# A change to a kernel

A Trainium2 kernel in raw Bass. Each change is traced through the code before it is run; then its result is given, and at the end why.

## The inputs

From the reference program:

~~~python
D_MODEL = 1024
BATCH = 1
SEQ = 512
DEPTH = 2
HGRN_HEADS = 4
HGRN_KEY = 128
HGRN_VAL = 128
HGRN_KW = HGRN_HEADS * HGRN_KEY
HGRN_VW = HGRN_HEADS * HGRN_VAL
HGRN_CHUNK = 64
POOL_WINDOWS = (2, 4, 8, 16)
POOL_GROUP = 128
POOL_WIDTH = POOL_GROUP * len(POOL_WINDOWS)
FOX_HEADS = 16
FOX_HEAD_DIM = 64
FOX_WIDTH = FOX_HEADS * FOX_HEAD_DIM
FOX_BLOCK = 128
EVEN_IN = 2 * HGRN_KW + 2 * HGRN_VW + 2 * POOL_WIDTH
EVEN_MIX = HGRN_VW + POOL_WIDTH
ODD_IN = 4 * FOX_WIDTH + FOX_HEADS
N_EVEN = (DEPTH + 1) // 2
N_ODD = DEPTH // 2
EPS = 1e-6
N_MIXERS = 3
CHUNK = 64
D_FF = 2816
LN_EPS = 1e-5
NORM_EPS = 1e-6
DN_ALPHA = (2 * DEPTH) ** 0.25
DN_BETA = (8 * DEPTH) ** -0.25
GLA_HEADS = 4
GLA_DK = D_MODEL // (2 * GLA_HEADS)
GLA_DV = D_MODEL // GLA_HEADS
GLA_KEY = GLA_HEADS * GLA_DK
GLA_VAL = GLA_HEADS * GLA_DV
GLA_RANK = 16
GLA_TAU = 16.0
GLA_SPLITS = (GLA_KEY, GLA_KEY, GLA_VAL, GLA_VAL, GLA_RANK)
RET_HEADS = 4
RET_DK = D_MODEL // RET_HEADS
ROPE_BASE = 10000.0
def setup_inputs(seed=0):
    out = dict(first_inputs(seed))
    for name, value in second_inputs(seed + 1).items():
        if name != "x":
            out[name + "_2"] = value
    return out
def setup_inputs(seed=0):
    import zlib
    import numpy as np
    out = dict(_drawn_inputs(seed))
    spreads = {}
    factors = {'hgrn_lb': 6.727,
     'hgrn_onorm_g': 6.816,
     'pool_scale': 7.462,
     'fox_qnorm_g': 8.0,
     'fox_knorm_g': 8.0,
     'gla_b_gate_2': 6.227,
     'gla_norm_g_2': 8.0,
     'ret_norm_g_2': 8.0}
    for name, (base, spread) in spreads.items():
        noise = np.random.default_rng([zlib.crc32(name.encode()), seed]).standard_normal(out[name].shape)
        drawn = base * np.exp(spread * noise) if base else spread * noise
        out[name] = __import__('jax').numpy.asarray(drawn.astype(out[name].dtype))
    for name, factor in factors.items():
        out[name] = (out[name] * factor).astype(out[name].dtype)
    return out
~~~

## The kernel

This version passes the check below. Parts that the changes do not touch are left out, as marked.

~~~python
from collections import defaultdict
from contextlib import ExitStack, contextmanager
import numpy as np
import concourse.bass as bass
from concourse import mybir
F32 = mybir.dt.float32
F32R = mybir.dt.float32r
I32 = mybir.dt.int32
ALU = mybir.AluOpType
ACT = mybir.ActivationFunctionType
AX = mybir.AxisListType.X
P = 128
T = 512
NT = T // P
D = 1024
KD = D // P
# ... lines 17 to 19 left out
NH = 4
# ... lines 21 to 24 left out
ALPHA = 4.0 ** 0.25
NEG = -1e30
CREDIT = 512
LEVELS = (1, 2, 4, 8, 16, 32, 64)
def _columns():
    at, out = 0, {}
# ... lines 31 to 60 left out
    rope = np.stack([np.cos(ang), np.sin(ang)], axis=1).astype(np.float32)
# ... lines 62 to 67 left out
    def __init__(self, prog, value, loop):
        self.prog, self.value, self.loop = prog, value, loop
class Progress:
    def __init__(self, k, name, eng, inc=1, credit=0):
        self.k, self.name, self.eng, self.inc = k, name, eng, inc
        self.sem = k.sem("s_" + name)
        self.n = credit
        self.seen = {}
        k.progs.append(self)
    def wait(self, *tokens):
        for t in tokens:
            if isinstance(t, str):
                self.k.wait_noted(self, t)
            elif isinstance(t, (list, tuple)):
                self.wait(*t)
            elif t is not None:
                self.k.wait_token(self, t)
class Kernel:
    def __init__(self, nc, ctx, counts):
        self.nc, self.ctx, self.counts = nc, ctx, counts
        self.loop, self.progs, self.noted, self.found = None, [], {}, {}
    def sem(self, name):
        return self.ctx.enter_context(self.nc.semaphore(name))
    def wait_token(self, me, t):
        L = self.loop
        if L is not None and t.loop is L:
            key = (t.prog.name, L.name)
            if me.seen.get(key, -1) < t.value:
                me.seen[key] = t.value
# ... lines 97 to 105 stand in the diff
        if L is None or (got and got[0].loop is L):
            for t in got:
# ... lines 108 to 114 stand in the diff
                continue
            key = (prog, L.name, "last")
            if me.seen.get(key, -1) < off:
                me.seen[key] = off
# ... lines 119 to 142 stand in the diff
            yield i
            self.loop = None
        L.end()
        self.weights.end_loop(n, pieces)
class Loop:
    def __init__(self, k, name, n, pieces):
        self.k, self.name, self.n, self.pieces = k, name, n, pieces
        known = k.counts.get(name)
        self.dry = known is None
# ... lines 152 to 158 stand in the diff
        per = {p.name: p.n - self.start[p.name] for p in self.k.progs}
        last = {a: [(t.prog.name, t.value - self.start[t.prog.name]) for t in b]
# ... lines 161 to 167 stand in the diff
class Weights:
    def __init__(self, k, raw, hi, lo):
        self.k, self.raw, self.hi, self.lo = k, raw, hi, lo
        self.loaded = [k.sem(f"s_loaded{s}") for s in range(SLOTS)]
        self.rounded = [k.sem(f"s_rounded{s}") for s in range(SLOTS)]
        self.split = [k.sem(f"s_split{s}") for s in range(SLOTS)]
        for s in range(SLOTS):
            k.nc.vector.sem_inc(self.split[s], 1)
        self.n = {what: [0] * SLOTS for what in ("load", "convert", "use")}
    def number(self, what, s, k=1, plus=0):
        L, n = self.k.loop, self.n[what][s]
# ... lines 179 to 185 left out
    def load(self, s, halves):
# ... lines 187 to 189 left out
        for dst, src in halves:
            sp.dma_start(dst, src).then_inc(self.loaded[s], 16)
    def convert(self, s, gate=None):
# ... lines 193 to 196 left out
        else:
            nc.gpsimd.wait_ge(self.loaded[s], self.number("convert", s, k=32))
            po = k.prog("pool")
            po.wait("gate")
            raw = self.raw[:, s, :].rearrange("p (c n) -> p c n", n=D)
            ins = nc.gpsimd.tensor_tensor(raw, raw, gate.unsqueeze(1).broadcast_to((P, 2, D)), ALU.mult)
            ins.then_inc(po.sem, 1)
            po.n += 1
            k.prog("act").wait(Token(po, po.n, k.loop))
        k.prog("act").wait(f"used{s}")
        nc.scalar.activation(self.hi[:, s, :], self.raw[:, s, :], ACT.Copy).then_inc(self.rounded[s], 1)
# ... lines 208 to 212 left out
        self.k.nc.tensor.wait_ge(self.split[s], self.number("use", s, plus=1))
# ... lines 214 to 218 left out
def emit(nc, ctx, k, a):
    def sb(name, shape, dt=F32, c=ctx):
        return c.enter_context(nc.sbuf_tensor(name, shape, dt))
    psum = ctx.enter_context(nc.psum_tensor("psum", [P, 8, T], F32))
    bank = [psum[:, b, :] for b in range(8)]
    acc = sb("acc", [P, NT, D])
    h_hi, h_lo = sb("h_hi", [P, KD, T], F32R), sb("h_lo", [P, KD, T], F32R)
    w_raw = sb("w_raw", [P, SLOTS, PIECE])
    w_hi, w_lo = sb("w_hi", [P, SLOTS, PIECE], F32R), sb("w_lo", [P, SLOTS, PIECE], F32R)
    oh_hi, oh_lo = sb("oh_hi", [P, 2, T], F32R), sb("oh_lo", [P, 2, T], F32R)
# ... lines 229 to 237 stand in the diff
        return consts[:, at + lo:at + lo + (size - lo if n is None else n)]
    ident, ones = const("ident"), const("ones")
    PE = Progress(k, "pe", nc.tensor, credit=CREDIT)
    SC = Progress(k, "act", nc.scalar, credit=CREDIT)
    VE = Progress(k, "dve", nc.vector, credit=CREDIT)
    PO = Progress(k, "pool", nc.gpsimd, credit=CREDIT)
    SP = Progress(k, "sp", nc.sync)
    for e in (PE, SC, VE, PO):
        e.eng.sem_inc(e.sem, CREDIT)
    W = k.weights = Weights(k, w_raw, w_hi, w_lo)
    def do(e, ins, note=None):
        ins.then_inc(e.sem, e.inc)
        e.n += e.inc
        t = Token(e, e.n, k.loop)
        if note:
            k.noted[note] = [t]
        return t
    def note(name, *tokens):
        k.noted[name] = [t for t in tokens if t is not None]
    queues = {}
    def dma(name, out, in_, eng=None):
        if name not in queues:
            queues[name] = Progress(k, "dma_" + name, eng or nc.gpsimd, inc=16)
        q = queues[name]
        return do(q, q.eng.dma_start(out, in_))
    def act(out, in_, func, *waits, **kw):
        SC.wait(*waits)
        return do(SC, nc.scalar.activation(out, in_, func, **kw))
    def tt(out, x, y, op, *waits, e=VE):
        e.wait(*waits)
        return do(e, e.eng.tensor_tensor(out, x, y, op))
    def ts(out, x, s1, s2, op0, op1, *waits, e=VE):
        e.wait(*waits)
        if s2 is None:
            return do(e, e.eng.tensor_scalar(out, x, s1, None, op0))
        return do(e, e.eng.tensor_scalar(out, x, s1, s2, op0, op1))
    def stt(out, x, s, y, op0, op1, *waits):
        VE.wait(*waits)
        return do(VE, nc.vector.scalar_tensor_tensor(out, x, s, y, op0, op1))
    def recip(out, x, *waits):
        VE.wait(*waits)
        return do(VE, nc.vector.reciprocal(out, x))
    def enter_scratch():
        for e in (SC, VE, PO, PE):
            e.wait("scratch")
    def wait_apart(*tokens):
        VE.wait(*tokens, "spare")
        do(VE, nc.vector.memset(spare[:], 0.0), "spare")
    mult, add, sub = ALU.mult, ALU.add, ALU.subtract
# ... lines 287 to 290 left out
    def project(s, c, b, last=True):
        PE.wait(f"bank{b}", "h7")
        for kk in range(KD):
# ... lines 294 to 299 left out
    def project_steps(s, b0, b1):
        PE.wait(f"bank{b0}", f"bank{b1}")
        for kk in range(KD):
            PE.wait(f"h{kk}")
# ... lines 304 to 309 left out
        done = do(PE, ins, f"used{s}")
# ... lines 311 to 316 left out
    def project_tokens(s, banks, c0=0, n=256, last=True):
        per = T // n
        done = []
        for t in range(NT):
            b = banks[t // per]
            if t % per == 0:
                PE.wait(f"bank{b}", "h7")
            o = bank[b][:, (t % per) * n:(t % per + 1) * n]
            for kk in range(KD):
# ... lines 326 to 329 left out
                ins = nc.tensor.matmul(o, h_hi[:, kk, x], w_lo[:, s, w], start=False, stop=kk == KD - 1)
            if t == NT - 1 and last:
                done.append(do(PE, ins, f"used{s}"))
            elif t % per == per - 1:
                done.append(do(PE, ins))
        return done
    def split_oh(c, value, *waits, hi=oh_hi, lo=oh_lo, free="oh"):
# ... lines 337 to 343 stand in the diff
            b = 4 + j % 4
            x, w = slice(t * P, (t + 1) * P), slice(c * D + n * T, c * D + (n + 1) * T)
            nc.tensor.matmul(bank[b][:], hi[:, c, x], w_hi[:, s, w], start=first, stop=False)
            nc.tensor.matmul(bank[b][:], lo[:, c, x], w_hi[:, s, w], start=False, stop=False)
            return nc.tensor.matmul(bank[b][:], hi[:, c, x], w_lo[:, s, w], start=False, stop=last)
        def evacuate(j, done):
            t, n = outs[j]
            b = 4 + j % 4
            dst = acc[:, t, n * T:(n + 1) * T]
            e = stt(dst, bank[b][:], scale, dst, mult, add, done, "acc")
            note(f"bank{b}", e)
            return e
        PE.wait(ready[0])
        for j in range(4):
            PE.wait(f"bank{4 + j}")
            part(j, order[0], True, False)
        PE.wait(ready[1])
        last = None
        for j in range(8):
            if j >= 4:
                PE.wait(f"bank{4 + j % 4}")
                part(j, order[0], True, False)
            ins = part(j, order[1], False, True)
            if j == 7:
                done = do(PE, ins, f"used{s}")
                note(free, done)
# ... lines 370 to 376 stand in the diff
        v = m.rearrange("(k p) n -> p k n", p=P)
        W.load(s, [(wview(s)[:, :, c * P:(c + 1) * P], v[:, :, bass.ds(cols[c], P)]) for c in range(2)])
    def load_wide(s, m, col):
# ... lines 380 to 383 left out
    def sigmoid_part(tmp, x, *waits):
        t = act(tmp, x, ACT.Exp, *waits, scale=-1.0)
# ... lines 386 to 388 left out
    t_x = dma("x", acc[:], a["x"].rearrange("b (t p) d -> p (b t) d", p=P))
    k.noted["acc"] = [t_x]
    vrow = val[:, 0, 0:2 * P].rearrange("p (g n) -> p g n", n=P)
    po_t = do(PO, nc.gpsimd.memset(vrow, 0.0))
# ... lines 393 to 398 stand in the diff
    vec, at = {}, 0
    PO.wait(po_t)
    for name, src, n in (
# ... lines 402 to 410 left out
        vec[name] = at
        at += n
    for name, src in (("qnorm", a["fox_qnorm_g"]), ("knorm", a["fox_knorm_g"])):
        for half in range(2):
            t_v = dma("vec", vrow[at:at + 1, 0, half * DH:(half + 1) * DH], src)
        vec[name] = at
# ... lines 417 to 425 left out
    SC.wait(t_tr)
    t_vc = act(vcol[:].rearrange("p g n -> p (g n)"), bank[0][:, 0:2 * P], ACT.Copy)
    note("bank0", t_vc)
    def vc(name, j, n=1, g=0):
        return vcol[:, g, bass.ds(vec[name] + j, n)]
# ... lines 431 to 443 left out
    cond = sb("cond", [P, 8])
    sg = sb("sg", [P, 8])
    t = sigmoid_part(sg[:], vc("c", 0, 8))
    t_cond = tt(cond[:], vc("c", 0, 8), sg[:], mult, t)
    mod = sb("mod", [P, 2, 24])
    first = ctx.enter_context(ExitStack())
# ... lines 450 to 456 stand in the diff
        PE.wait(f"bank{b}", t_cond)
        for j in range(6):
            r, n = j % AR, base + j // AR + 1
            SP.wait(f"ada{r}")
            nc.sync.dma_start(ada_raw[:, r, :].rearrange("p (k n) -> p k n", n=P),
                              w[:, :, bass.ds(i * 768 + j * P, P)]).then_inc(ada_loaded[r], 16)
            nc.tensor.wait_ge(ada_loaded[r], i * 32 + 16 * n)
            for kk in range(KD):
                ins = nc.tensor.matmul(bank[b][:, j:j + 1], ada_raw[:, r, kk * P:(kk + 1) * P],
                                       cond[:, kk:kk + 1], start=kk == 0, stop=kk == KD - 1)
            t = do(PE, ins, f"ada{r}")
        t = tt(mod[:, l, bass.ds(i * 6, 6)], bank[b][:, 0:6], vc("ada_b", l * 24 + i * 6, 6), add, t)
# ... lines 469 to 522 stand in the diff
        t3 = ts(ex[:, 2, :], ex[:, 1, :], edge[:, 1:2], None, mult, None, t2)
        PE.wait(t3, f"bank{b0}", f"bank{b1}")
        for n, (b, o, j, rhs) in enumerate(((b0, 0, 0, q0[:, P:2 * P]), (b0, 1, 0, ex[:, 0, :]), (b0, 2, 0, ex[:, 2, :]),
# ... lines 526 to 536 left out
    def diag_scores(kk, qq, b, *waits):
        PE.wait(f"bank{b}", *waits)
# ... lines 539 to 550 left out
    def masked_diag(ST, mask, kk, qq, b, *waits):
        t = diag_scores(kk, qq, b, *waits)
        return t, keep_diag(ST, mask, b, t)
    def head_values(b, v, c, ST, *waits):
        PE.wait(f"bank{b}", *waits)
        for j in range(NT):
            ins = nc.tensor.matmul(bank[b][:, j * P:T], v[:, j, c * P:(c + 1) * P],
# ... lines 558 to 560 left out
        return x.rearrange("p (j n) -> p j n", n=n)
    with ExitStack() as c2:
# ... lines 563 to 576 stand in the diff
        do(PO, nc.gpsimd.memset(ST[:], 0.0))
        do(PO, nc.gpsimd.memset(s_qs[:], 0.0))
# ... lines 579 to 585 stand in the diff
            PO.wait("e_pw")
            t_pw = dma("pool_w", s_pw[:], a["pool_w"][0][bass.ds(i, 1)].rearrange("g c d -> (g c) d"))
# ... lines 588 to 598 left out
            VE.wait(t)
# ... lines 600 to 633 left out
            ready = level_operands(0)
            td = diag_scores(s_key[:], s_q[:], 6, t_key, t_q)
            next(steps)
            for n in range(len(LEVELS)):
# ... lines 638 to 642 left out
                ready = after
                next(steps)
            u = keep_diag(ST[:], const("level", (len(LEVELS) - 1) * P, P), 6 + len(LEVELS) % 2, td)
# ... lines 646 to 652 stand in the diff
            t = act(s_u[:, 0, 16:16 + T], bank[0][:], ACT.Copy, tu, "e_u")
            t_u = act(s_E[:, 0, :], bank[0][:], ACT.Copy, "e_E0")
            note("bank0", t_u)
            nc.scalar.preload_act_table_set("natural_log_exp_and_others")
            VE.wait(t_u)
            for n in range(4):
                sh = 2 ** n
                src, dst = s_u[:, n % 2, :], s_u[:, (n + 1) % 2, :]
# ... lines 661 to 672 left out
            r1 = split_oh(1, s_gb, t)
            note("e_qs0", r1)
            tp = head_values(2, s_v[:], 0, ST[:], u, t_v, t_cr)
# ... lines 676 to 679 left out
            t = do(PE, nc.tensor.matmul(bank[3][:], ones, s_sq, start=True, stop=True))
            t = act(s_rs, bank[3][:], ACT.Ln, t, scale=1.0 / P, bias=eps[:, 0:1])
            note("bank3", t)
# ... lines 683 to 700 stand in the diff
        hi, lo = sb(name + "_hi", [P, KD, P], F32R, ctx2), sb(name + "_lo", [P, KD, P], F32R, ctx2)
        t0 = dma(name, raw[:], m.rearrange("(k p) n -> p k n", p=P)[:, :, col:col + 16])
        t1 = do(PO, nc.gpsimd.memset(hi[:].bitcast(F32), 0.0))
        t2 = do(PO, nc.gpsimd.memset(lo[:].bitcast(F32), 0.0))
        t3 = act(hi[:, :, 0:16], raw[:], ACT.Copy, t0, t2)
        t4 = tt(lo[:, :, 0:16], raw[:], hi[:, :, 0:16].bitcast(F32), sub, t3)
        PE.wait(t4, "h7", f"bank{b}")
        for kk in range(KD):
            ins = three(bank[b][:], hi[:, kk, :], lo[:, kk, :], h_hi[:, kk, :], h_lo[:, kk, :],
                        kk == 0, kk == KD - 1)
        return do(PE, ins)
    def log_sigmoid(out, tmp, xb, *waits):
        t = act(tmp, xb, ACT.Abs, *waits)
# ... lines 714 to 724 stand in the diff
        with ExitStack() as c3:
            t = narrow(odd_w, 4096, 0, c3, "fl")
# ... lines 727 to 730 left out
            PO.wait(t)
            t1 = do(PO, nc.gpsimd.memset(tmp[:], 1.0))
            VE.wait(t1, t)
# ... lines 734 to 744 left out
        def head_norm(dst, g, src, b, *waits):
            tb = []
            for c in range(2):
                t = act(o_sq[:, c, :], bank[src + c][:], ACT.Square, waits[c], "o_S0")
# ... lines 749 to 752 left out
            for c in range(2):
                t = act(o_rs[:, c, :], bank[b + c][:], ACT.Ln, tb[c], f"o_PT{c}", scale=1.0 / DH, bias=eps[:, 0:1])
                note(f"bank{b + c}", t)
                t = act(o_rs[:, c, :], o_rs[:, c, :], ACT.Exp, t, scale=-0.5)
                t = stt(dst[:, c, :], bank[src + c][:], g, o_rs[:, c, :], mult, mult, t, "o_qk")
# ... lines 758 to 764 stand in the diff
            W.convert(1)
            for hh in range(4):
# ... lines 767 to 795 left out
            def scores(n):
# ... lines 797 to 810 left out
                VE.wait(y)
# ... lines 812 to 861 left out
            PE.wait("bank4", "bank5", ready[-1])
            for c in range(2):
# ... lines 864 to 868 left out
                if c == 0:
                    r0 = r
# ... lines 871 to 894 stand in the diff
            t = act(f_s[:, s, :], bank[2 * s][:], ACT.Silu, tg, f"f_h{s}")
            note(f"bank{2 * s}", t)
            t = tt(f_h[:, s, :], f_s[:, s, :], bank[2 * s + 1][:], mult, t, tu)
            note(f"bank{2 * s + 1}", t)
# ... lines 899 to 905 stand in the diff
            W.convert(1)
            W.convert(2)
            W.use(0)
            r0 = hidden(0)
            if more:
                W.convert(0)
# ... lines 912 to 954 stand in the diff
            enter_scratch()
            low = sb("g_low", [16, T], c=c2)
            with ExitStack() as c3:
# ... lines 958 to 960 left out
                note("scratch", t_low)
            enter_scratch()
# ... lines 963 to 979 stand in the diff
                load_rows(1, a["gla_w_out_2"][0], (i * 256, i * 256 + P))
                PO.wait("g_wg")
                t_wg = dma("w_gate", g_wg[:], a["gla_w_gate_2"][0][:, bass.ds(i * P, P)])
# ... lines 983 to 988 left out
                VE.wait(t, "g_c")
# ... lines 990 to 1036 left out
                PE.wait(t_v, *k.noted["bank5"], *k.noted["bank4"])
# ... lines 1038 to 1042 left out
                for c in range(2):
                    PE.wait(tsq[c])
                    ins = nc.tensor.matmul(bank[0][:], ones, g_sq[:, c, :], start=c == 0, stop=c == 1)
# ... lines 1046 to 1050 left out
                for c in range(2):
# ... lines 1052 to 1054 left out
                    r.append(split_oh(c, g_r[:, c, :], u))
                note("g_x", u)
                note("g_sq", u)
# ... lines 1058 to 1095 stand in the diff
                for s in range(2):
                    load_rows(s, a["ret_w_out_2"][0], (i * 512 + s * 256, i * 512 + s * 256 + P))
                W.convert(1)
# ... lines 1099 to 1137 left out
                for q in range(NT):
                    PE.wait(f"bank{q}")
                    for j in range(q + 1):
                        ins = nc.tensor.matmul(bank[q][:], ST[:, j, (q - j) * P:(q - j + 1) * P], r_v[:, j, :],
                                               start=j == 0, stop=j == q)
                    tp = do(PE, ins)
                    VE.wait(tp)
                    t = do(VE, nc.vector.bn_stats(stat[:, q, 0:6], bank[q][:]))
                    wait_apart(t)
                    t = do(VE, nc.vector.bn_aggr(stat[:, q, 12:14], stat[:, q, 0:6]))
                    t = act(stat[:, q, 14:15], stat[:, q, 13:14], ACT.Ln, t, bias=eps[:, 0:1])
# ... lines 1149 to 1155 stand in the diff
                r = []
                for c in range(4):
                    PE.wait(f"bank{4 + c}")
# ... lines 1159 to 1164 left out
                note("r_g", x)
                W.convert(1)
                W.use(0)
# ... lines 1168 to 1189 stand in the diff
        "gla_w_out_2", "ret_w_in_2", "ret_norm_g_2", "ret_w_out_2"]
def kernel(**inputs):
    import numpy as _np
# ... lines 1193 to 1197 left out
    counts = {}
    for _ in range(2):
# ... lines 1200 to 1203 left out
        counts = build(nc, a, counts)
    r = _run(nc, [{f"in_{n}": v for n, v in arrays.items()}], core_ids=[0])
    return r.results[0]["out"]
~~~

## The check

Each version is built for the chip and then run in the instruction-level simulator with its race detector on. The run must end, and the outputs must be finite and agree with the reference within bounds. A version can fail by a data race, a semaphore race, a deadlock, NaN or inf, wrong values, a read of memory that it has not written, or a refusal by the build. The simulator fills memory that was never written with NaN and refuses most reads of bytes that still belong to an earlier tile.

## Change 1, to the kernel above

~~~diff
--- before.py
+++ after.py
@@ -97,9 +97,9 @@
                 me.eng.wait_ge(t.prog.sem, L.i * L.per(t.prog) + t.value if L.per(t.prog) else t.value)
             return
         value = t.value if t.loop is None else t.value + (t.loop.n - 1) * t.loop.per(t.prog)
-        if me.seen.get(t.prog.name, -1) < value:
-            if L is None:
-                me.seen[t.prog.name] = value
+        key = t.prog.name if L is None else (t.prog.name, L.name, "before")
+        if max(me.seen.get(t.prog.name, -1), me.seen.get(key, -1)) < value:
+            me.seen[key] = value
             me.eng.wait_ge(t.prog.sem, value)
     def wait_noted(self, me, name):
         L, got = self.loop, self.noted.get(name, [])
@@ -108,7 +108,7 @@
                 self.wait_token(me, t)
             return
         for t in got:
-            self.wait_token_before(me, t)
+            self.wait_token(me, t)
         for prog, off in L.last.get(name, []):
             p = self.prog(prog)
             if (me.seen.get((prog, L.name), -1)) >= 0:
@@ -119,24 +119,11 @@
                 value = L.start[prog] + off - L.per(p)
                 assert value > 0 or L.dry, (name, prog, value)
                 me.eng.wait_ge(p.sem, L.i * L.per(p) + max(value, 1))
-    def wait_token_before(self, me, t):
-        value = t.value if t.loop is None else t.value + (t.loop.n - 1) * t.loop.per(t.prog)
-        if me.seen.get(t.prog.name, -1) < value:
-            L = self.loop
-            if L.dry:
-                L.hoist.append((me.name, t.prog.name, value))
-            else:
-                raise AssertionError("a wait of the first round was not met before the loop")
     def prog(self, name):
         return next(p for p in self.progs if p.name == name)
     @contextmanager
     def rounds(self, name, n, pieces):
         L = Loop(self, name, n, pieces)
-        for me, prog, value in self.counts.get(name, {}).get("hoist", []):
-            m = self.prog(me)
-            if m.seen.get(prog, -1) < value:
-                m.seen[prog] = value
-                m.eng.wait_ge(self.prog(prog).sem, value)
         with self.nc.Fori(0, n) as i:
             L.i = i
             self.loop = L
@@ -152,7 +139,6 @@
         self.pers = {} if self.dry else known["per"]
         self.last = {} if self.dry else known["last"]
         self.start = defaultdict(int, {p.name: p.n for p in k.progs})
-        self.hoist = []
     def per(self, prog):
         return self.pers.get(prog.name, 0)
     def end(self):
@@ -161,7 +147,7 @@
                 for a, b in self.k.noted.items() if b and b[0].loop is self}
         if not self.dry:
             assert per == self.pers and last == self.last, self.name
-        self.k.found[self.name] = {"per": per, "last": last, "hoist": self.hoist}
+        self.k.found[self.name] = {"per": per, "last": last}
         self.pers = per
         for p in self.k.progs:
             p.n = self.start[p.name] + self.n * per[p.name]
@@ -229,9 +215,10 @@
     consts = sb("consts", [P, NCOLS])
     vcol = sb("vcol", [P, 2, P])
     eps = sb("eps", [P, 3])
+    alpha = sb("alpha", [P, 1])
     zero8, spare = sb("zero8", [P, KD]), sb("spare", [P, 1])
     col8 = sb("col8", [P, 2, KD])
-    val = sb("val", [P, 2, T])
+    val = sb("val", [P, 4, T])
     stat = sb("stat", [P, NT, 24])
     def const(name, lo=0, n=None):
         at, size = COLS[name]
@@ -337,7 +324,7 @@
         t1 = act(hi[:, c, :], value, ACT.Copy, free, *waits)
         t2 = tt(lo[:, c, :], value, hi[:, c, :].bitcast(F32), sub, t1)
         return t2
-    def out_step(s, ready, scale=1.0, order=(0, 1), hi=oh_hi, lo=oh_lo, free="oh"):
+    def out_step(s, ready, scale=1.0, order=(0, 1), hi=oh_hi, lo=oh_lo, free="oh", then=None):
         outs = [(t, n) for t in range(NT) for n in range(2)]
         def part(j, c, first, last):
             t, n = outs[j]
@@ -370,7 +357,11 @@
             else:
                 done = do(PE, ins)
             last = evacuate(j, done)
+            if then and j % 2 == 1:
+                then.tile(j // 2, last)
         note("acc", last)
+        if then:
+            then.features()
     def wview(s, n=256):
         return w_raw[:, s, :].rearrange("p (k n) -> p k n", n=n)
     def load_columns(s, m, cols):
@@ -393,6 +384,7 @@
     do(PO, nc.gpsimd.memset(eps[:, 0:1], EPS))
     do(PO, nc.gpsimd.memset(eps[:, 1:2], LN_EPS))
     do(PO, nc.gpsimd.memset(zero8[:], 0.0))
+    do(PO, nc.gpsimd.memset(alpha[:], ALPHA))
     t_eps = do(PO, nc.gpsimd.memset(eps[:, 2:3], 1.0))
     for e in (SC, VE, PE):
         e.wait(t_consts, t_eps)
@@ -450,7 +442,6 @@
     gate = sb("gate", [P, D], c=first)
     AR = 3
     ada_buf = ctx.enter_context(ExitStack())
-    ada_raw = sb("ada_raw", [P, AR, 1024], c=ada_buf)
     ada_loaded = [k.sem(f"s_ada_loaded{r}") for r in range(AR)]
     def ada_group(l, i, base, b):
         w = a["ada_w"][l].rearrange("(k p) n -> p k n", p=P)
@@ -469,54 +460,121 @@
         note(f"bank{b}", t)
         note("mod", t)
     even_w, odd_w = a["even_w_in"][0], a["odd_w_in"][0]
-    with k.rounds("ada0", 4, []) as i:
-        ada_group(0, i, 0, 7)
-    def modulated_norm(l, ctx2):
-        xn = sb(f"xn{l}", [P, NT, D], c=ctx2)
-        t = ts(col8[:, 0, :], mod[:, l, 8:16], 1.0, None, add, None, "mod", "col8")
-        t_s = tt(col8[:, 0, :], col8[:, 0, :], vc("norm_g", l * 8, 8), mult, t)
-        for j in range(KD):
-            t = ts(val[:, j % 2, 0:P], ident, mod[:, l, 16 + j:17 + j], None, mult, None,
-                   "mod", f"val{j % 2}")
-            PE.wait(t, f"bank{j // 4}")
-            tp = do(PE, nc.tensor.matmul(bank[j // 4][:, (j % 4) * P:(j % 4 + 1) * P], ones,
-                                         val[:, j % 2, 0:P], start=True, stop=True))
-            note(f"val{j % 2}", tp)
-            if j % 4 == 3:
-                t = act(gate[:, (j // 4) * T:(j // 4 + 1) * T], bank[j // 4][:], ACT.Copy, tp)
-                note(f"bank{j // 4}", t)
-        note("gate", t)
-        ssq = stat[:, :, 0]
-        for tt_ in range(NT):
-            t = act(xn[:, tt_, :], acc[:, tt_, :], ACT.Square, "acc", accum_out=stat[:, tt_, 0:1])
-        t = act(stat[:, :, 1], ssq, ACT.Ln, t, scale=1.0 / D, bias=eps[:, 0:1])
-        t = act(stat[:, :, 1], stat[:, :, 1], ACT.Exp, t, scale=-0.5)
-        for q in range(NT):
-            t = ts(xn[:, q, :], acc[:, q, :], stat[:, q, 1:2], None, mult, None, t)
-        to_features(xn, col8[:, 0, :], mod[:, l, 0:8], t, t_s)
-    def to_features(src, g, b, *waits):
-        PE.wait(*waits)
-        for j in range(8):
-            PE.wait(f"bank{j}")
+    diag4 = val[:, 3, :].rearrange("p (t n) -> p t n", n=P)
+    class Boundary:
+        def __init__(self, gain, shift, by_diag=False):
+            self.gain, self.shift, self.by_diag = gain, shift, by_diag
+            self.ready = [None] * NT
+        def tile(self, t, ready):
+            self.ready[t] = ready
+        def features(self):
+            lo4, hi4 = range(4), range(4, KD)
+            order = ((0, lo4), (1, lo4), (0, hi4), (1, hi4), (2, lo4), (2, hi4), (3, lo4), (3, hi4))
+            for t, chunks in order:
+                PE.wait(self.ready[t])
+                rhs = diag4[:, t, :] if self.by_diag else ident
+                for j in chunks:
+                    if t == 0:
+                        PE.wait(f"bank{j}")
+                    o, x = bank[j][:, t * P:(t + 1) * P], acc[:, t, j * P:(j + 1) * P]
+                    if self.by_diag:
+                        ins = nc.tensor.matmul(o, x, rhs, start=True, stop=True)
+                    else:
+                        ins = nc.tensor.transpose(o, x, rhs)
+                done = do(PE, ins)
+                if t == 3 and chunks is lo4:
+                    done4 = done
+            note("transposed", done)
+            if self.by_diag:
+                note("val3", done)
+            g, b = self.gain, self.shift
+            def parts(j):
+                d = done4 if j < 4 else done
+                x, v = bank[j][:], val[:, j % 4, :]
+                if j % 2 == 0:
+                    hi = act(h_hi[:, j, :], x, ACT.Identity, d, scale=g[:, j:j + 1], bias=b[:, j:j + 1])
+                    f = act(v, x, ACT.Identity, f"val{j % 4}", scale=g[:, j:j + 1], bias=b[:, j:j + 1])
+                else:
+                    f = ts(v, x, g[:, j:j + 1], b[:, j:j + 1], mult, add, d, f"val{j % 4}")
+                    hi = act(h_hi[:, j, :], v, ACT.Copy, f)
+                note(f"bank{j}", f)
+                return hi, f
+            made = [parts(0)]
+            for j in range(KD):
+                if j + 1 < KD:
+                    made.append(parts(j + 1))
+                hi, f = made[j]
+                t = tt(h_lo[:, j, :], val[:, j % 4, :], h_hi[:, j, :].bitcast(F32), sub, hi, f)
+                note(f"val{j % 4}", t)
+                note(f"h{j}", t)
+            self.rest()
+        def rest(self):
+            pass
+    class Modulated(Boundary):
+        def __init__(self, l):
+            t = ts(col8[:, 0, :], mod[:, l, 8:16], 1.0, None, add, None, "mod", "col8")
+            self.cols = tt(col8[:, 0, :], col8[:, 0, :], vc("norm_g", l * 8, 8), mult, t)
+            SC.wait(self.cols)
+            super().__init__(col8[:, 0, :], mod[:, l, 0:8], by_diag=True)
+        def tile(self, t, ready):
+            x = stat[:, t, 0:1]
+            r = act(val[:, 0:2, :], acc[:, t, :].rearrange("p (a b) -> p a b", a=2), ACT.Square, ready,
+                    "val0", "val1", accum_out=x)
+            note("val0", r)
+            note("val1", r)
+            r = act(x, x, ACT.Ln, r, scale=1.0 / D, bias=eps[:, 0:1])
+            r = act(x, x, ACT.Exp, r, scale=-0.5)
+            self.ready[t] = ts(diag4[:, t, :], ident, x, None, mult, None, r, "transposed")
+    def spread_gate(l):
+        v = val[:, 0:2, :].rearrange("p a (j n) -> p (a j) n", n=P)
+        t = tt(v, ident.unsqueeze(1).broadcast_to((P, KD, P)),
+               mod[:, l, 16:24].unsqueeze(2).broadcast_to((P, KD, P)), mult, "mod", "val0", "val1", "val2", "val3")
+        for c in range(2):
+            PE.wait(t, f"bank{c}")
+            tp = do(PE, nc.tensor.matmul(bank[c][:], ones, val[:, c, :], start=True, stop=True))
+            note(f"val{c}", tp)
+            t_g = act(gate[:, c * T:(c + 1) * T], bank[c][:], ACT.Copy, tp, "gate")
+            note(f"bank{c}", t_g)
+        note("gate", t_g)
+    with ExitStack() as c2:
+        NP = 3 * D // 256
+        RING = 6
+        first_w = sb("ada_first", [P, RING, KD * 256], c=c2)
+        w0 = a["ada_w"][0].rearrange("(k p) n -> p k n", p=P)
+        def fetch(n):
+            SP.wait(f"ada_free{n % RING}")
+            note(f"arrived{n}", dma(f"ada_first{n % RING}", first_w[:, n % RING, :].rearrange("p (k n) -> p k n", n=256),
+                                    w0[:, :, n * 256:(n + 1) * 256], nc.sync))
+        for n in range(RING):
+            fetch(n)
+        def first_columns(n0, n1, b):
+            PE.wait(f"bank{b}", t_cond)
+            for n in range(n0, n1):
+                PE.wait(f"arrived{n}")
+                for c in range(2):
+                    for kk in range(KD):
+                        ins = nc.tensor.matmul(bank[b][:, 2 * n + c:2 * n + c + 1],
+                                               first_w[:, n % RING, kk * 256 + c * P:kk * 256 + (c + 1) * P],
+                                               cond[:, kk:kk + 1], start=kk == 0, stop=kk == KD - 1)
+                t = do(PE, ins, f"ada_free{n % RING}")
+                if n + RING < NP:
+                    fetch(n + RING)
+            cols = slice(2 * n0, 2 * n1)
+            t = tt(mod[:, 0, cols], bank[b][:, cols], vc("ada_b", 2 * n0, 2 * (n1 - n0)), add, t)
+            note(f"bank{b}", t)
+            note("mod", t)
+            return t
+        for e in (SC, VE, PE):
+            e.wait(t_x)
+        first_columns(0, 2 * NP // 3, 7)
+        start = Modulated(0)
         for t in range(NT):
-            for j in range(KD):
-                done = do(PE, nc.tensor.transpose(bank[j][:, t * P:(t + 1) * P],
-                                                  src[:, t, j * P:(j + 1) * P], ident))
-        for j in range(KD):
-            v = val[:, j % 2, :]
-            if j % 2 == 0:
-                t = act(v, bank[j][:], ACT.Identity, done, f"val{j % 2}", scale=g[:, j:j + 1], bias=b[:, j:j + 1])
-            else:
-                t = ts(v, bank[j][:], g[:, j:j + 1], b[:, j:j + 1], mult, add, done, f"val{j % 2}")
-            note(f"bank{j}", t)
-            t = act(h_hi[:, j, :], v, ACT.Copy, t)
-            t = tt(h_lo[:, j, :], v, h_hi[:, j, :].bitcast(F32), sub, t)
-            note(f"val{j % 2}", t)
-            note(f"h{j}", t)
-        note("transposed", done)
-    with ExitStack() as c2:
-        modulated_norm(0, c2)
-    note("scratch", *k.noted["transposed"])
+            start.tile(t, None)
+        start.features()
+        first_columns(2 * NP // 3, NP, 0)
+        spread_gate(0)
+    note("scratch", *k.noted["gate"])
+    ada_raw = sb("ada_raw", [P, AR, 1024], c=ada_buf)
     def cross_tiles(q0, kend, edge, ex, ST, vw, b0, b1, *waits):
         t1 = ts(ex[:, 0, :], q0[:, 2 * P:3 * P], edge[:, 1:2], None, mult, None, *waits)
         t2 = ts(ex[:, 1, :], q0[:, 3 * P:4 * P], edge[:, 2:3], None, mult, None)
@@ -563,14 +621,14 @@
         enter_scratch()
         s_q, s_key, s_cum = (sb(n, [P, T], c=c2) for n in ("e_q", "e_key", "e_cum"))
         s_v = sb("e_v", [P, NT, P], c=c2)
-        s_ga = sb("e_ga", [P, T], c=c2)
+        s_ga, s_ex = val[:, 1, :], val[:, 0, 0:3 * P].rearrange("p (a n) -> p a n", n=P)
         s_u = sb("e_u", [P, 2, 16 + T], c=c2)
         s_d, s_E = sb("e_d", [P, 2, T], c=c2), sb("e_E", [P, 2, T], c=c2)
         s_qs, s_ks = sb("e_qs", [P, 2, T], c=c2), sb("e_ks", [P, 2, T], c=c2)
         s_q0, s_kend = sb("e_q0", [P, T], c=c2), sb("e_kend", [P, T], c=c2)
         s_gb = s_ks[:, 0, :]
         s_f = s_kend
-        s_ex, s_edge = sb("e_ex", [P, 3, P], c=c2), sb("e_edge", [P, NT], c=c2)
+        s_edge = sb("e_edge", [P, NT], c=c2)
         ST = sb("e_ST", [P, NT * 640], c=c2)
         s_sq, s_rs = s_qs[:, 1, :], s_ks[:, 1, :]
         s_pw = sb("e_pw", [P, P], c=c2)
@@ -579,7 +637,7 @@
         do(PO, nc.gpsimd.memset(s_ks[:], 0.0))
         t_z = do(PO, nc.gpsimd.memset(s_u[:], 0.0))
         SC.wait(t_z); VE.wait(t_z)
-        def even_body(i):
+        def even_body(i, then=None):
             load_columns(0, even_w, (i * P, i * P + 512))
             load_columns(1, even_w, (i * P + 1024, i * P + 1536))
             load_columns(2, even_w, (i * P + 2048, i * P + 2560))
@@ -646,7 +704,7 @@
             tu = tgb = k.noted["project"][0]
             note("e_key", td)
             note("e_q", td)
-            t_ga = act(s_ga[:], bank[3][:], ACT.Silu, tga, "e_ga")
+            t_ga = act(s_ga, bank[3][:], ACT.Silu, tga, "e_ga")
             note("bank3", t_ga)
             t_gb = act(s_gb, bank[1][:], ACT.Silu, tgb, "e_qs0")
             note("bank1", t_gb)
@@ -683,18 +741,20 @@
             t = act(s_rs, s_rs, ACT.Exp, t, scale=-0.5)
             t = stt(s_rs, bank[2][:], vc("onorm", i), s_rs, mult, mult, t)
             note("bank2", t)
-            t = tt(s_ga[:], s_ga[:], s_rs, mult, t, t_ga)
+            t = tt(s_ga, s_ga, s_rs, mult, t, t_ga)
             note("e_qs1", t)
-            r0 = split_oh(0, s_ga[:], t)
+            r0 = split_oh(0, s_ga, t)
             note("e_ga", r0)
-            ada_group(1, i, 8, 7)
+            ada_group(1, i, 0, 7)
             W.convert(0)
             W.use(1)
-            out_step(1, (r1, r0), order=(1, 0))
+            out_step(1, (r1, r0), order=(1, 0), then=then and then())
         W.convert(0)
-        with k.rounds("even", NH, [0, 1, 2, 1]) as i:
+        with k.rounds("even", NH - 1, [0, 1, 2, 1]) as i:
             even_body(i)
-    note("scratch", *k.noted["acc"])
+        even_body(NH - 1, then=lambda: Modulated(1))
+        spread_gate(1)
+    note("scratch", *k.noted["h7"], *k.noted["gate"])
     ada_buf.close()
     def narrow(m, col, b, ctx2, name):
         raw = sb(name + "_raw", [P, KD, 16], c=ctx2)
@@ -714,11 +774,6 @@
         t = act(tmp, tmp, ACT.Exp, t, scale=-1.0)
         t = act(tmp, tmp, ACT.Ln, t, bias=eps[0:tmp.shape[0], 2:3])
         return stt(out, xb, 0.0, tmp, ALU.min, sub, t)
-    with ExitStack() as c2:
-        enter_scratch()
-        modulated_norm(1, c2)
-        note("scratch", *k.noted["transposed"])
-    odd_w = a["odd_w_in"][0]
     with ExitStack() as c2:
         enter_scratch()
         cum = sb("o_cum", [FOX_H, T], c=c2)
@@ -758,7 +813,7 @@
                 note(f"bank{src + c}", t)
                 note(f"o_PT{c}", t)
             return t
-        def odd_body(i):
+        def odd_body(i, then=None):
             for s, col in ((0, 0), (1, 1024), (2, 2048), (0, 3072)):
                 load_wide(s, odd_w, i * 256 + col)
             load_rows(1, a["odd_w_out"][0], (i * 256, i * 256 + P))
@@ -871,24 +926,67 @@
             note("o_g", x)
             W.convert(0)
             W.use(1)
-            out_step(1, (r0, r))
-        with k.rounds("odd", 4, [0, 1, 2, 0, 1]) as i:
+            out_step(1, (r0, r), then=then)
+        class Plain(Boundary):
+            def rest(self):
+                PO.wait("transposed")
+                note("acc", do(PO, nc.gpsimd.tensor_tensor(
+                    acc[:], acc[:], alpha[:, 0:1].unsqueeze(2).broadcast_to((P, NT, D)), mult)))
+        with k.rounds("odd", 3, [0, 1, 2, 0, 1]) as i:
             odd_body(i)
-        note("scratch", *k.noted["acc"])
+        odd_body(3, then=Plain(const("ones"), zero8))
+        note("scratch", *k.noted["acc"], *k.noted["h7"])
     first.close()
-    enter_scratch()
-    to_features(acc, const("ones"), zero8, "acc")
-    for q in range(NT):
-        t = ts(acc[:, q, :], acc[:, q, :], ALPHA, None, mult, None, "transposed")
-    note("acc", t)
     lng, lnb = sb("lng", [P, D]), sb("lnb", [P, D])
-    def ffn(l, w, last=False):
+    class LayerNorm(Boundary):
+        def __init__(self, l, m, final=False):
+            at = (l * 3 + m) * KD
+            self.final, self.out = final, []
+            PO.wait("ln_vec")
+            dma("ln_vec", lng[:], a["ln_g_2"][l, m].partition_broadcast(P))
+            self.vec = dma("ln_vec", lnb[:], a["ln_b_2"][l, m].partition_broadcast(P))
+            super().__init__(vcol[:, 1, at:at + 8], vcol[:, 1, 48 + at:56 + at])
+        def begin(self):
+            if not self.final:
+                act(lng[:], lng[:], ACT.Copy, self.vec, scale=ALPHA)
+                self.vec = act(lnb[:], lnb[:], ACT.Copy, scale=ALPHA)
+            return self
+        def tile(self, t, ready):
+            s = stat[:, t, :]
+            VE.wait(ready)
+            for n in range(2):
+                r = do(VE, nc.vector.bn_stats(s[:, 6 * n:6 * n + 6], acc[:, t, n * T:(n + 1) * T]))
+            VE.wait(r)
+            r = do(VE, nc.vector.bn_aggr(s[:, 12:14], s[:, 0:12]))
+            mean, rstd, shift = s[:, 12:13], s[:, 14:15], s[:, 15:16]
+            r = act(rstd, s[:, 13:14], ACT.Ln, r, bias=eps[:, 1:2])
+            r = act(rstd, rstd, ACT.Exp, r, scale=-0.5)
+            if not self.final:
+                r = stt(shift, mean, -1.0, rstd, mult, mult, r)
+                self.ready[t] = act(acc[:, t, :], acc[:, t, :], ACT.Identity, r, scale=rstd, bias=shift)
+                return
+            r = stt(acc[:, t, :], acc[:, t, :], mean, lng[:], sub, mult, r, self.vec)
+            r = stt(acc[:, t, :], acc[:, t, :], rstd, lnb[:], mult, add, r)
+            SP.wait(r)
+            self.out.append(dma("out", a["out"].rearrange("b (t p) d -> t p (b d)", p=P)[t], acc[:, t, :], nc.sync))
+        def features(self):
+            if self.final:
+                SP.wait(self.out[-1])
+            else:
+                super().features()
+        def rest(self):
+            for t in range(NT):
+                g = tt(acc[:, t, :], acc[:, t, :], lng[:], mult, "transposed", self.vec, e=PO)
+                g = tt(acc[:, t, :], acc[:, t, :], lnb[:], add, g, e=PO)
+            note("acc", g)
+            note("ln_vec", g)
+    def ffn(l, w):
         with ExitStack() as c2:
             enter_scratch()
             f_s, f_h = sb(f"f_s{l}{w}", [P, 2, T], c=c2), sb(f"f_h{l}{w}", [P, 2, T], c=c2)
-            ffn_rounds(f_s, f_h, l, w, last)
-            note("scratch", *k.noted["acc"])
-    def ffn_rounds(f_s, f_h, l, w, last):
+            ffn_rounds(f_s, f_h, l, w)
+            note("scratch", *k.noted["acc"], *k.noted["h7"])
+    def ffn_rounds(f_s, f_h, l, w):
         w_in, w_out = a["ffn_w_in_2"][l, w], a["ffn_w_out_2"][l, w]
         def hidden(s):
             tg = tu = project_pair(s, 2 * s, 2 * s + 1)
@@ -899,7 +997,7 @@
             r = split_oh(s, f_h[:, s, :], t)
             note(f"f_h{s}", r)
             return r
-        def body(i, more=True):
+        def body(i, more=True, then=None):
             load_columns(0, w_in, (i * 256, i * 256 + DFF))
             load_columns(1, w_in, (i * 256 + P, i * 256 + P + DFF))
             load_rows(2, w_out, (i * 256, i * 256 + P))
@@ -912,43 +1010,14 @@
             W.use(1)
             r1 = hidden(1)
             W.use(2)
-            out_step(2, (r0, r1), scale=0.5)
+            out_step(2, (r0, r1), scale=0.5, then=then)
         n = DFF // 256
+        final = (l, w) == (1, 1)
         nc.scalar.preload_act_table(ACT.Silu)
-        with k.rounds(f"ffn{l}{w}", n - last, [0, 1, 2]) as i:
+        then = LayerNorm(l, 2 * w, final)
+        with k.rounds(f"ffn{l}{w}", n - 1, [0, 1, 2]) as i:
             body(i)
-        if last:
-            body(n - 1, more=False)
-    def layer_norm(l, m, final=False):
-        at = (l * 3 + m) * KD
-        PO.wait("ln_vec")
-        dma("ln_vec", lng[:], a["ln_g_2"][l, m].partition_broadcast(P))
-        t_vec = dma("ln_vec", lnb[:], a["ln_b_2"][l, m].partition_broadcast(P))
-        VE.wait("acc")
-        for q in range(NT):
-            for n in range(2):
-                t = do(VE, nc.vector.bn_stats(stat[:, q, 6 * n:6 * n + 6], acc[:, q, n * T:(n + 1) * T]))
-        VE.wait(t)
-        for q in range(NT):
-            t = do(VE, nc.vector.bn_aggr(stat[:, q, 12:14], stat[:, q, 0:12]))
-        t = act(stat[:, :, 14], stat[:, :, 13], ACT.Sqrt, t, bias=eps[:, 1:2])
-        t = recip(stat[:, :, 14], stat[:, :, 14], t)
-        for q in range(NT):
-            t = ts(acc[:, q, :], acc[:, q, :], stat[:, q, 12:13], stat[:, q, 14:15], sub, mult, t)
-        if not final:
-            to_features(acc, vcol[:, 1, at:at + 8], vcol[:, 1, 48 + at:56 + at], t)
-            t = k.noted["transposed"][0]
-        scale = 1.0 if final else ALPHA
-        for q in range(NT):
-            g = stt(acc[:, q, :], acc[:, q, :], scale, lng[:], mult, mult, t, t_vec)
-            g = stt(acc[:, q, :], lnb[:], scale, acc[:, q, :], mult, add, g)
-            if final:
-                SP.wait(g)
-                t_out = dma("out", a["out"].rearrange("b (t p) d -> t p (b d)", p=P)[q], acc[:, q, :], nc.sync)
-        note("acc", g)
-        note("ln_vec", g)
-        if final:
-            SP.wait(t_out)
+        body(n - 1, more=not final, then=then.begin())
     def gla():
         m = a["gla_w_in_2"][0]
         with ExitStack() as c2:
@@ -963,17 +1032,17 @@
             g_wg = sb("g_wg", [16, P], c=c2)
             g_q, g_k, g_x, g_l, g_c64, g_c128 = (sb("g_" + n, [P, T], c=c2)
                                                 for n in ("q", "k", "x", "l", "c64", "c128"))
-            g_v, g_r = sb("g_v", [P, NT, 256], c=c2), sb("g_r", [P, 2, T], c=c2)
+            g_v, g_r = sb("g_v", [P, NT, 256], c=c2), val[:, 1:3, :]
             g_E, g_d = sb("g_E", [P, 3, T], c=c2), sb("g_d", [P, 2, T], c=c2)
             g_qd, g_kinv, g_k64, g_q0, g_kend = (sb("g_" + n, [P, T], c=c2)
                                                 for n in ("qd", "kinv", "k64", "q0", "kend"))
-            g_ex, g_edge = sb("g_ex", [P, 3, P], c=c2), sb("g_edge", [P, NT], c=c2)
+            g_ex, g_edge = val[:, 0, 0:3 * P].rearrange("p (a n) -> p a n", n=P), sb("g_edge", [P, NT], c=c2)
             ST = sb("g_ST", [P, NT * 640], c=c2)
             g_sq, g_rs = g_d, g_x
             t_z = do(PO, nc.gpsimd.memset(ST[:], 0.0))
             SC.wait(t_z); VE.wait(t_z); PE.wait(t_low)
             nc.scalar.preload_act_table_set("natural_log_exp_and_others")
-            def body(i):
+            def body(i, then=None):
                 load_columns(0, m, (i * P, i * P + 512))
                 load_wide(1, m, i * 256 + 1024)
                 load_wide(2, m, i * 256 + 2048)
@@ -1058,38 +1127,40 @@
                 note("g_r", r[1])
                 W.convert(0)
                 W.use(1)
-                out_step(1, r)
-            with k.rounds("gla", NH, [0, 1, 2, 1]) as i:
+                out_step(1, r, then=then)
+            then = LayerNorm(0, 1)
+            with k.rounds("gla", NH - 1, [0, 1, 2, 1]) as i:
                 body(i)
-            note("scratch", *k.noted["acc"])
+            body(NH - 1, then=then.begin())
+            note("scratch", *k.noted["acc"], *k.noted["h7"])
     def retention():
         m = a["ret_w_in_2"][0]
         with ExitStack() as c2:
             enter_scratch()
-            rope, dec = sb("r_rope", [P, 2, T], c=c2), sb("r_dec", [P, NH, T], c=c2)
-            t1 = dma("rope", rope[:], a["rope"])
+            cos, dec = sb("r_cos", [P, T], c=c2), sb("r_dec", [P, NH, T], c=c2)
+            sin, ng = val[:, 3, :], val[:, 2, :]
+            dma("rope", cos[:], a["rope"][:, 0, :])
+            t1 = dma("rope", sin, a["rope"][:, 1, :])
             t2 = dma("decay", dec[:], a["ret_decay"])
-            ng = sb("r_ng", [P, T], c=c2)
-            t3 = dma("ret_g", ng[:], a["ret_norm_g_2"][0].partition_broadcast(P))
+            t3 = dma("ret_g", ng, a["ret_norm_g_2"][0].partition_broadcast(P))
             VE.wait(t1, t2, t3)
             qr, kr = sb("r_q", [P, 2, T], c=c2), sb("r_k", [P, 2, T], c=c2)
             r_t = val
             r_v, r_g = sb("r_v", [P, NT, T], c=c2), sb("r_g", [P, NT, T], c=c2)
             ST = sb("r_ST", [P, NT, T], c=c2)
             o2_hi, o2_lo = sb("o2_hi", [P, 2, T], F32R, c2), sb("o2_lo", [P, 2, T], F32R, c2)
-            cos, sin = rope[:, 0, :], rope[:, 1, :]
             nc.scalar.preload_act_table_set("natural_log_exp_and_others")
             def rotate(dst, b, tks, *waits):
                 x1, x2 = bank[b][:], bank[b + 1][:]
-                t = tt(dst[:, 0, :], x1, cos, mult, *tks, *waits)
+                t = tt(dst[:, 0, :], x1, cos[:], mult, *tks, *waits)
                 u = tt(r_t[:, 0, :], x2, sin, mult)
                 t = tt(dst[:, 0, :], dst[:, 0, :], r_t[:, 0, :], sub, u)
                 t = tt(dst[:, 1, :], x1, sin, mult)
                 note(f"bank{b}", t)
-                u = tt(r_t[:, 1, :], x2, cos, mult)
+                u = tt(r_t[:, 1, :], x2, cos[:], mult)
                 note(f"bank{b + 1}", u)
                 return tt(dst[:, 1, :], dst[:, 1, :], r_t[:, 1, :], add, u)
-            def body(i):
+            def body(i, then=None):
                 for s, col in ((0, i * 256), (1, i * 256 + 1024), (2, i * 512 + 2048), (0, i * 512 + 2304),
                                (1, i * 512 + 4096), (2, i * 512 + 4352)):
                     load_wide(s, m, col)
@@ -1149,7 +1220,7 @@
                     t = act(stat[:, q, 14:15], stat[:, q, 14:15], ACT.Exp, t, scale=-0.5)
                     t = ts(r_t[:, q % 2, :], bank[q][:], stat[:, q, 12:13], stat[:, q, 14:15], sub, mult, t)
                     note(f"bank{q}", t)
-                    t = tt(r_t[:, q % 2, :], r_t[:, q % 2, :], ng[:], mult, t)
+                    t = tt(r_t[:, q % 2, :], r_t[:, q % 2, :], ng, mult, t)
                     t = tt(r_g[:, q, :], r_g[:, q, :], r_t[:, q % 2, :], mult, t, t_g)
                 note("pv", tp)
                 PE.wait(t)
@@ -1168,22 +1239,18 @@
                 out_step(0, r[0:2])
                 W.convert(0)
                 W.use(1)
-                out_step(1, r[2:4], hi=o2_hi, lo=o2_lo, free="o2")
-            with k.rounds("ret", NH, [0, 1, 2, 0, 1, 2, 0, 1]) as i:
+                out_step(1, r[2:4], hi=o2_hi, lo=o2_lo, free="o2", then=then)
+            then = LayerNorm(1, 1)
+            with k.rounds("ret", NH - 1, [0, 1, 2, 0, 1, 2, 0, 1]) as i:
                 body(i)
-            note("scratch", *k.noted["acc"])
+            body(NH - 1, then=then.begin())
+            note("scratch", *k.noted["acc"], *k.noted["h7"])
     ffn(0, 0)
-    layer_norm(0, 0)
     gla()
-    layer_norm(0, 1)
     ffn(0, 1)
-    layer_norm(0, 2)
     ffn(1, 0)
-    layer_norm(1, 0)
     retention()
-    layer_norm(1, 1)
-    ffn(1, 1, last=True)
-    layer_norm(1, 2, final=True)
+    ffn(1, 1)
 _INS = ["x", "c", "norm_g", "ada_w", "ada_b", "hgrn_lb", "even_w_in", "hgrn_onorm_g", "pool_w", "pool_scale",
         "even_w_out", "odd_w_in", "fox_b_f", "fox_qnorm_g", "fox_knorm_g", "odd_w_out", "ffn_w_in_2",
         "ffn_w_out_2", "ln_g_2", "ln_b_2", "gla_w_in_2", "gla_w_gate_2", "gla_b_gate_2", "gla_norm_g_2",
~~~

### Trace

1. Hunks in order.
- `wait_token`: tokens from before a loop are waited inside it under key "before"; hoisting and `wait_token_before` are removed.
- New `alpha` [P,1]; `val` grows to [P,4,T].
- `out_step` gains `then.tile` and `then.features`.
- `ada_raw` is allocated later; `Boundary`, `Modulated` and `spread_gate` replace `modulated_norm` and `to_features`; the `ada_first` ring [P,6,2048] uses banks 7 and 0.
- Even block: `s_ga`, `s_ex` move into `val[:,1]`, `val[:,0]`; `ada_group` base 8 becomes 0; the last round is peeled.
- Odd block is peeled with `Plain`; `LayerNorm` replaces `layer_norm`; ffn, gla and ret are peeled.
- `g_r`, `g_ex`, `sin`, `ng` move into `val`.

2. Waits in loops. A pre-loop token is now waited with a constant value each round, which always covers round 0. The `continue` on `me.seen.get((prog, L.name))` is unchanged. After `L.end()`, loop tokens become `value + (n-1)*per`, so peeled bodies wait on the true final counts.

3. `ada_group` base. `wait_ge(ada_loaded[r], i*32 + 16*n)` with base 0 gives n = 1,1,1,2,2,2. The `ada0` loop that contributed 128 is gone. At i=0 the waits are 16 and 32; at the peeled i=3 they are 112 and 128, matching 8 loads per slot. `mod[:,1,18:24]` is written at i=3 before `then and then()` builds `Modulated(1)`, which waits "mod".

4. The ring. NP = 12. `first_columns(0,8,7)` writes bank 7 columns 0..15 and fetches pieces 6..11, each behind `ada_free{n%6}`. Each slot has its own semaphore: 16 for the first load, 32 for the second. The second call writes bank 0 columns 16..23 after `bank0`, noted by `parts(0)`. `first_w` takes 48 KiB, against the removed `xn` at 16 KiB and `ada_raw` at 12 KiB. The total cannot be formed, since `SLOTS`, `PIECE` and `NCOLS` are left out. Reuse of those bytes by `ada_raw`: its DMA follows `load_columns` on SP and waits only `ada{r}`. SP's last wait on PE was `ada_free5` for piece 5. Whether the PE count that `ada{r}` waits for in round 0 (`wait_noted`) covers the use of those bytes is not traced here.

5. `Modulated.tile` writes `val[:,0:2]` on ScalarE after "val0" and "val1".
- First use: no such note exists. `vrow` lives in `val[:,0]`; its PE reader `t_tr` was waited by SC, which closes it.
- `Modulated(1)`: those notes date from `spread_gate(0)`, yet `val[:,1]` is now `s_ga`. Its last reader is the `tt` of `split_oh` (`r0`). PE waits `ready[1]` = `r0`, `evacuate` waits `done`, and SC waits `ready`, so the chain holds. `s_ex` readers on PE precede `done`.

6. `diag4` in `val[:,3]`. `ts(diag4[:, t, :], ident, x, ..., r, "transposed")` is on VectorE. First use has no earlier writer. For l=1 the earlier writer is `parts(7)` and the last reader is the `h_lo` tt of chunk 7, both on VectorE, and the r chain passes through later VectorE tokens. `parts(3)` overwrites `val[:,3]` while PE may still read `diag4[:,3]` for chunks 4..7, because `d` is `done4`. The line `note("val3", done)` makes it wait for the last matmul.

7. `features` banks. Each chunk j waits `bank{j}` at t == 0. Banks 4..7 are noted by evacuations 4..7; `features` is emitted after all eight. Matmuls complete in program order on TensorE per the Trainium skill, "TensorE: Matmul & The Clock Gate", so `done4` covers banks 0..3. In `parts`, even j has both bank readers on ScalarE. Odd j reads the bank on VectorE only. Each bank has one reading engine.

8. Slot reuse in `val[:, j%4]`. `parts(j+1)` is emitted before tt(j). `parts(4)` is emitted at j=3, after tt(0) noted `val0`, and `parts(7)` after tt(3). For even j, `f` has no wait on `d` of its own, but SC already waited `d` for `hi`. For odd j VectorE reads `col8` written on VectorE; `self.ready` writes came after ScalarE chains that followed `SC.wait(self.cols)`, giving a transitive order. The overwrite of `h_hi` follows `done`, later than all PE projections.

9. `col8[:,0]` rewrite for l=1 waits "col8", which the printed lines never note. Its ScalarE readers in `parts` are covered by VectorE's tt waits on `hi, f`.

10. `spread_gate(1)` rewrites `gate` on ScalarE after "gate" and `tp`. GpSimd reads `gate` in `convert`, followed by `k.prog("act").wait(Token(po, ...))`, so ScalarE has seen every such read. The trailing `W.convert(0)` of the peeled even body comes before `spread_gate(1)`; it converts an odd-block projection piece. The printed calls take no `gate` argument.

11. `Plain.rest`: GpSimd multiplies `acc` by broadcast `alpha` after "transposed". `alpha` was set before `t_eps` on GpSimd, which other engines waited, and the PE token is later. All operands are SBUF.

12. `LayerNorm.begin`. Two acts scale `lng` and `lnb` after `self.vec` = 32 on the queue; `self.vec` becomes the second act, whose count covers both. The DMAs wait "ln_vec" from the previous `rest`. In `tile`, `bn_aggr` follows `VE.wait(r)`; `stt(shift...)` reads `mean` behind the chain aggr, Ln, Exp. The in-place act on `acc[:,t]` follows both evacuations of tile t, as `last` is the later token. In `rest`, the ScalarE write of `acc` is covered through "transposed". The maths: normalized·(α·g)+α·b matches the old scale. Final: (x−mean)·g·rstd+b, correct.

13. Retention. `sin` = `val[:,3]` and `ng` = `val[:,2]` are written by GpSimd-issued DMAs after `enter_scratch`, which includes PO; "scratch" of `ffn(1,0)` now holds `h7`, the last VectorE tt over `val`, covering chunks 6 and 7. `r_t` touches only slots 0 and 1. `ng` is [P,T], as before. In the closing `features`, `val2` is written by ScalarE after `d`, which follows `ready`, itself later than the `ng` readers on VectorE. `val3` is written on VectorE after `done4`.

14. gla and even blocks. `g_r`, `g_ex`, `s_ga`, `s_ex` are first written after `enter_scratch`. For the even block "scratch" is `gate`, the ScalarE copy of bank 1, which waited `tp` for c=1, after both PE reads of `val[:,0:2]`. For gla, `h7` covers it. `stat` in the retention loop is reused by `tile` after `ready`, later than its VectorE readers.

15. Remaining same-engine point: in `spread_gate`, the tt writes `val[:,0:2]` after all four `val` notes, and reads `mod[:,l,16:24]` after "mod".

16. Weighing. No printed line gives a certain fault. Possible ones: the `ada_raw` DMA over `first_w` bytes (step 4), which is not traced to the end though `W.load` of later pieces follows PE use, and SBUF space. The riskiest new access among printed lines is `parts(3)` over `diag4`, closed by `note("val3", done)`. The forecast is a pass, with a data race the likeliest alternative.

Verdict before the run: it passes the check (chance of passing: 57 in 100).

### Result

The version passed the check.

## Why change 1 passed

A near version failed with a data race:

~~~text
PsumBankConflict: PSUM bank conflict (core 0): Activation READ(psum) and the earlier DVE READ(psum) both use PSUM bank 0, partitions 0-31, and nothing orders them: the earlier instruction is DVE instruction #21 and engine Activation is only synchronized with DVE instructions through #20.
[cut]
~~~

From that version to this one:

~~~diff
--- before.py
+++ after.py
@@ -492,10 +492,11 @@
                 d = done4 if j < 4 else done
                 x, v = bank[j][:], val[:, j % 4, :]
-                hi = act(h_hi[:, j, :], x, ACT.Identity, d, scale=g[:, j:j + 1], bias=b[:, j:j + 1])
-                if j % 2 == 1:
-                    f = act(v, x, ACT.Identity, d, f"val{j % 4}", scale=g[:, j:j + 1], bias=b[:, j:j + 1])
+                if j % 2 == 0:
+                    hi = act(h_hi[:, j, :], x, ACT.Identity, d, scale=g[:, j:j + 1], bias=b[:, j:j + 1])
+                    f = act(v, x, ACT.Identity, f"val{j % 4}", scale=g[:, j:j + 1], bias=b[:, j:j + 1])
                 else:
                     f = ts(v, x, g[:, j:j + 1], b[:, j:j + 1], mult, add, d, f"val{j % 4}")
-                note(f"bank{j}", hi, f)
+                    hi = act(h_hi[:, j, :], v, ACT.Copy, f)
+                note(f"bank{j}", f)
                 return hi, f
             made = [parts(0)]
~~~

The sharpest place is the PSUM evacuation in `parts`. The Trainium skill, "PSUM — Partial Sum Buffer", states that two different engines touching one bank and quadrant at once collide, two reads included.

In the near version, even j ran `hi = act(h_hi[:, j, :], x, ...)` on ScalarE and `f = ts(v, x, ...)` on VectorE. Both read `bank[j]`. `hi` waited only on `d`, and `f` waited on `d` and a `val` note, so neither waited on the other. The message reports that kind of pair: an Activation read and a DVE read of bank 0 with nothing ordering them. The message gives no source lines, but the diff changes only `parts` and the version after it passes, so these are the two reads of `bank[0]` in `parts(0)`. Message and skill page agree.

This version gives each bank a single reading engine inside `parts`. For `j % 2 == 0` both reads are `act` calls on ScalarE. For odd j only `ts` reads the bank, and `hi = act(h_hi[:, j, :], v, ACT.Copy, f)` reads SBUF after waiting on `f`. `note(f"bank{j}", f)` holds the last bank reader: for even j, `f` is the later ScalarE count. The passing kernel's `to_features` was protected the same way, with one read per bank and `h_hi` copied from `v`. This version on the chip: not run.

The trace in hindsight. Step 7 decided it: "Each bank has one reading engine" names the property the near version lacked. Step 6 closed the overwrite of `diag4` with `note("val3", done)`. Two steps are worded wrongly, though their conclusions stand. Step 8 says that the overwrite of `h_hi` follows `done`, but for chunks 0 to 3 `d` is `done4`, which also comes after the projections on TensorE. Step 12 gives `self.vec` as 32, which holds only for the first `LayerNorm`, because each later one adds 32 to the queue's count. Step 4 left the `ada_raw` DMA over `first_w` bytes untraced, and its SBUF total rested on left-out lines. Step 16's statement that `W.load` of later pieces "follows PE use" was a guess, since no printed line shows it. The result settles both open doubts for this check: the build found space, and the race detector reported no unordered access for `ada_raw`.

To carry over. When an evacuation of a PSUM bank is split between ScalarE and VectorE, list every reader of each bank with its engine. Two reads of one bank and quadrant from different engines must be ordered, for example by a wait between them, because waiting on the same matmul token does not order them.
